# A change to a kernel

A Trainium2 kernel in raw Bass. Each change is traced through the code before it is run; then its result is given, and at the end why.

## The inputs

From the reference program:

~~~python
D_MODEL = 1024
BATCH = 1
SEQ = 128
DEPTH = 1
DEC_BATCH = 1
DEC_SEQ = 512
PAST_LEN = 128
GRID_W = 64
NA_HEADS = 8
NA_HEAD_DIM = 64
NA_WIDTH = NA_HEADS * NA_HEAD_DIM
NA_KH = 8
NA_KW = 16
NA_QB = 16
NA_KB = NA_QB + NA_KW
NA_SCALE = NA_HEAD_DIM ** -0.5
Q_BLOCK = 128
M_HEADS = 4
M_DK = 128
M_DV = 128
M_WIDTH = M_HEADS * M_DV
M_CHUNK = 128
M_SCALE = M_DK ** -0.5
M_F_BIAS_LO = 3.0
M_F_BIAS_HI = 6.0
CONV_WIDTH = 512
CONV_K = 3
D_FF = ((8 * D_MODEL // 3 + 255) // 256) * 256
N_BRANCH = 3
N_MOD = 6
EPS = 1e-6
NEG = -1e30
SPLITS = ([NA_WIDTH] * 3
          + [M_HEADS * M_DK, M_HEADS * M_DK, M_WIDTH, M_WIDTH, 2 * M_HEADS, 2 * M_HEADS]
          + [CONV_WIDTH] * 3
          + [N_BRANCH * D_MODEL])
D_IN = sum(SPLITS)
SPLIT_IDX = np.cumsum(SPLITS)[:-1].tolist()
kernel_name = 'hybrid_na_mlstm_conv_diffusion_step'
~~~

The reference program's inputs, by name, type and shape:

~~~text
x_prompt: float32 [1, 128, 1024]
x_sample: float32 [1, 512, 1024]
c: float32 [1, 1024]
cache_k: float32 [1, 1, 8, 128, 64]
cache_v: float32 [1, 1, 8, 128, 64]
state_C: float32 [1, 1, 2, 4, 128, 128]
state_n: float32 [1, 1, 2, 4, 128]
state_m: float32 [1, 1, 2, 4]
c_ctx: float32 [1024]
w_ada: float32 [1, 1024, 6144]
b_ada: float32 [1, 6144]
g_pre_mix: float32 [1, 1024]
g_post_mix: float32 [1, 1024]
g_pre_ffn: float32 [1, 1024]
g_post_ffn: float32 [1, 1024]
w_in: float32 [1, 1024, 8208]
b_gate: float32 [1, 3072]
m_b_i: float32 [1, 2, 4]
m_b_f: float32 [1, 2, 4]
na_rpb: float32 [1, 8, 15, 31]
m_norm_g: float32 [1, 512]
conv_w: float32 [1, 3, 512]
w_br_na: float32 [1, 512, 1024]
w_br_m: float32 [1, 512, 1024]
w_br_cv: float32 [1, 512, 1024]
w_out: float32 [1, 1024, 1024]
w_ffn_gate: float32 [1, 1024, 2816]
w_ffn_up: float32 [1, 1024, 2816]
w_ffn_down: float32 [1, 2816, 1024]
~~~

## The kernel

This version passes the check below. Parts that the changes do not touch are left out, as marked.

~~~python
import concourse.bass as bass
from concourse import mybir
from contextlib import ExitStack
F32 = mybir.dt.float32
F32R = mybir.dt.float32r
ALU = mybir.AluOpType
ACT = mybir.ActivationFunctionType
X = mybir.AxisListType.X
P = 128
D = 1024
KD = D // P
CTX, LAT = 128, 512
T = LAT + CTX
HT = T // 2
TT = T // P
EPS = 1e-6
HEADS, DH = 8, 64
GRID, ROWS = 64, LAT // 64
QB, KB, KW = 16, 32, 16
NQB = GRID // QB
KSTART = [min(max(j * QB - KW // 2, 0), GRID - KB) for j in range(NQB)]
SHIFT = [16 - (j * QB - KSTART[j]) for j in range(NQB)]
BTYPE = [0, 1, 1, 2]
NKEY = ROWS * KB + CTX
MH, DK = 4, 128
CH = LAT // P
RW = 36
FF = 2816
FK = FF // P
UW = 256
BIG = 1e30
ROOM = 212832
NA_SCALE = DH ** -0.5
M_SCALE = DK ** -0.5
C_NAQ, C_NAK, C_NAV, C_MQ, C_MK, C_MV, C_MO, C_MIF = 0, 512, 1024, 1536, 2048, 2560, 3072, 3584
C_CB, C_CC, C_CX, C_GATE = 3600, 4112, 4624, 5136
# ... lines 37 to 40 left out
def weight_units():
    u = []
# ... lines 43 to 53 stand in the diff
    late = {2: [[(4, i), (3, i)] for i in range(4)], 0: [[(2, i)] for i in range(4)],
            1: [[(5, i)] for i in range(4)]}
# ... lines 56 to 75 left out
UNITS = weight_units()
BLOCKS_HELD = 4
FIRST_ADA = 8
def parts_of(n):
    kind, _, kc, w = UNITS[n]
# ... lines 81 to 83 left out
BLOCKS = [(n, p) for n in range(len(UNITS)) for p in range(parts_of(n))]
BLOCK_OF = {np_: b for b, np_ in enumerate(BLOCKS)}
def block_shape(b):
# ... lines 87 to 93 stand in the diff
NA_UNITS = ([("lat", hp, j) for hp in (0, 1) for j in range(NQB)] + [("ctx", 0, 0)]
            + [("lat", hp, j) for hp in (2, 3) for j in range(NQB)] + [("ctx", 1, 0)])
ML_UNITS = []
for dr in range(2):
    for hp in range(2):
        ML_UNITS.append((CH, dr, hp, True, True))
for st in range(CH):
    for dr in range(2):
        for hp in range(2):
            ML_UNITS.append((st if dr == 0 else CH - 1 - st, dr, hp, st == 0, st == CH - 1))
# ... lines 104 to 110 stand in the diff
    def group(kind, unit, *what, bank=None):
        g = len(groups)
        groups.append(dict(kind=kind, unit=unit, what=what, eng=drain_engine(kind, what),
                           bank=g % 4 if bank is None else bank))
        plan.append(("group", g))
        return g
    def tiles(n):
        kind = UNITS[n][0]
# ... lines 119 to 122 left out
    def use(n, *parts):
        split_to(BLOCK_OF[n, parts[0]] + BLOCKS_HELD, BLOCK_OF[n, parts[0]])
        for p in parts:
            plan.append(("use", BLOCK_OF[n, p]))
    def split_to(end, now=None):
        while ahead[0] < min(end, len(BLOCKS)):
            b = ahead[0]
            if now is not None and b >= BLOCKS_HELD and is_ada(b - BLOCKS_HELD) and b - 2 > now:
                break
            plan.append(("split", ahead[0]))
            ahead[0] += 1
    held = []
    side = []
    def unit(n):
        for j, emit in enumerate(tiles(n)):
            if j % 2 == 0 and j // 2 < parts_of(n):
                use(n, j // 2)
            if UNITS[n][:2] == ("br", (1, 3)):
                plan.append(("out_split", j, j + 1))
            if UNITS[n][:2] == ("cc", 0) and j == 0:
                plan.append(("mstat",))
            if UNITS[n][:2] == ("cx", 0) and j == 0:
                plan.append(("mexp",))
            if UNITS[n][:2] == ("cx", 0) and j == 3:
                plan.append(("mcols",))
            if side:
                plan.extend(side.pop(0))
            if held:
                plan.append(held.pop())
            emit()
# ... lines 153 to 186 stand in the diff
        kind, which = UNITS[n][0], UNITS[n][1]
        if kind == "ada":
# ... lines 189 to 191 left out
        else:
            if kind == "mif":
                for s in side:
                    plan.extend(s)
# ... lines 196 to 208 stand in the diff
                    side += [[("na", 0, s)], [("na", 1, s)]]
        if kind == "cx" and which == 0:
# ... lines 211 to 245 left out
        group(k, UNIT_OF[(k, i)], f, h, bank=(4 if k == "fu" else 0) + 2 * h + f)
# ... lines 247 to 291 left out
PLAN, GROUPS, _rounds = make_plan()
# ... lines 293 to 295 left out
GROUPS_A_ROUND = 8
DRAINS_A_ROUND = 4
assert BLOCKS_HELD == 4
def drains(eng, g):
    return sum(1 for x in GROUPS[:g + 1] if x["eng"] == eng)
def last_user(bank, g):
    prev = [i for i in range(g) if GROUPS[i]["bank"] == bank]
    return prev[-1] if prev else None
# ... lines 304 to 310 stand in the diff
    kind, which = UNITS[n][:2]
    parts = [s for s in PLAN if s[0] == "part"]
# ... lines 313 to 316 left out
def origin(b):
    n, part = BLOCKS[b]
    kind, which = UNITS[n][:2]
# ... lines 320 to 325 stand in the diff
        return "w_out", 4 * which[1] + 2 * part, which[0] * 512
    if kind == "down":
        return "w_ffn_down", DOWN_FIRST[which[1]] + 2 * part, which[0] * 512
    if kind in ("fg", "fu"):
        return ("w_ffn_gate" if kind == "fg" else "w_ffn_up"), 0, which * UW + part * P
    if kind == "gate":
# ... lines 332 to 338 stand in the diff
ADA = [n for n, u in enumerate(UNITS) if u[0] == "ada"]
def ada_slot(n):
# ... lines 341 to 343 left out
for _g, _x in enumerate(GROUPS):
# ... lines 345 to 351 stand in the diff
        ctx.enter_context(nc.sbuf_tensor("whole", [P, ROOM // 4], F32))
        def at(name, shape, offset, dt=F32):
            size = 4
            for n in shape[1:]:
                size *= n
            assert offset + size <= ROOM, name
            return nc.alloc_sbuf_tensor_at(name, shape, dt, offset=base + offset)
        def chain(start, *items):
            got = []
            for name, shape, dt in items:
                got.append(at(name, shape, start, dt))
                size = 4
                for n in shape[1:]:
                    size *= n
                start += (size + 31) // 32 * 32
            return got, start
        (raw, w_hi, w_lo, h_hi, h_lo), R0 = chain(
            0, ("raw", [P, BLOCKS_HELD, 1024], F32), ("w_hi", [P, BLOCKS_HELD, 1024], F32R),
            ("w_lo", [P, BLOCKS_HELD, 1024], F32R),
            ("h_hi", [P, KD, T], F32R), ("h_lo", [P, KD, T], F32R))
        (cst, cols, mod, half_bg, cond, small, adarow, gbias, neghalf), R1 = chain(
            R0, ("cst", [P, 736], F32), ("cols", [P, NROWS], F32), ("mod", [P, 4, KD, 2], F32),
            ("half_bg", [P, 24], F32), ("cond", [P, KD, 32], F32),
            ("small", [P, 64], F32), ("adarow", [P, 2, UW], F32), ("gbias", [RW, 3], F32),
            ("neghalf", [P, 8], F32))
        ident = cst[:, 0:128]
# ... lines 378 to 392 stand in the diff
        ada0 = at("ada0", [P, FIRST_ADA, KD * UW], ROOM - FIRST_ADA * KD * UW * 4)
        (bo_hi, bo_lo, cl, cout, hsum, mnat, mcols, dec, e_sb, st_sb, kw_sb, tmp_sb, num_sb, merged, gt), _e = chain(
# ... lines 395 to 406 left out
        mo = at("mo", [P, MH, T], MQ)
# ... lines 408 to 413 left out
        (xb, xn, junk2), _e = chain(
            R1 + 20480 + 8192 + 27648, ("xb", [P, 2, D], F32), ("xn", [P, 2, D], F32), ("junk2", [P, D], F32))
        h32 = at("h32", [P, 2, KD, P], _e)
        (ff, sg, y2, yb, yb_junk), _e = chain(
            R1 + 20480 + 8192, ("ff", [P, FK, T], F32), ("sg", [P, 4, HT], F32),
            ("y2", [P, TT, 512], F32), ("yb", [P, 2, 512], F32), ("yb_junk", [P, 512], F32))
        assert _e <= ROOM
        ps = ctx.enter_context(nc.psum_tensor("ps", [P, 8, 512], F32))
        A = [ps[:, 4 + i, :] for i in range(4)]
        def sem(name):
            return ctx.enter_context(nc.semaphore(name))
        def sems(names):
            return [sem(n) for n in names.split()]
        const_in, cols_in, kc_in, gb_in = sems("const_in cols_in kc_in gb_in")
        ada_in = [sem(f"ada_in{i}") for i in range(FIRST_ADA)]
# ... lines 429 to 442 stand in the diff
            "na_sc na_add na_max na_exp na_prob na_tr na_pt na_pv na_out")
        f_neg, f_exp, f_ln, s_exp_in, s_exp, nat_rd, ms_tr, ms_rd, m_fin = sems(
            "f_neg f_exp f_ln s_exp_in s_exp nat_rd ms_tr ms_rd m_fin")
        ml_a, ml_dm, ml_e, ml_kw, ml_st, ml_b, ml_tmp, ml_c, ml_h = sems(
            "ml_a ml_dm ml_e ml_kw ml_st ml_b ml_tmp ml_c ml_h")
        conv_rd, bo_hid, bo_lod, merged_add = sems("conv_rd bo_hid bo_lod merged_add")
        mo_rd, hm_sq, hm_rstd, hm_nrm, hm_tr, hm_out = sems("mo_rd hm_sq hm_rstd hm_nrm hm_tr hm_out")
        mg_hid, mg_lod, y0_sq, y_sq, y_rstd, x1_rd = sems("mg_hid mg_lod y0_sq y_sq y_rstd x1_rd")
        x1_sq, x1_rstd, xn_rd, n2_tr, n2_ev, n2_hid, n2_lod = sems("x1_sq x1_rstd xn_rd n2_tr n2_ev n2_hid n2_lod")
        ffs_hi, ffs_lo, z0_sq, z_sq, z_rstd, fin_rd = sems("ffs_hi ffs_lo z0_sq z_sq z_rstd fin_rd")
        stored, c_out = sem("stored"), sems("c_out0 c_out1")
        block = ctx.enter_context(nc.Block())
        def half(h):
            return slice(h * HT, (h + 1) * HT)
        def tok(t):
# ... lines 458 to 464 stand in the diff
            kc, w = block_shape(b)
            return buf[:, b % BLOCKS_HELD, :].rearrange("p (k w) -> p k w", k=kc)
        def weight(buf, n, k, f=0):
# ... lines 468 to 474 stand in the diff
        def source(b, rnd=0):
# ... lines 476 to 479 left out
        def load_bias(eng, landed, hp):
            eng.dma_start(braw[:, :, :], a["rpb"][hp]).then_inc(landed, 16)
        @block.sync
        def _(sp):
            sp.dma_start(cols[:, :], a["cols"]).then_inc(cols_in, 16)
            def load(b, rnd=0):
                if b >= BLOCKS_HELD and is_ada(b - BLOCKS_HELD):
                    wait_release(sp, b - BLOCKS_HELD)
                elif b >= BLOCKS_HELD:
                    wait_lo(sp, b - BLOCKS_HELD, rnd)
                sp.dma_start(raw[:, b % BLOCKS_HELD, :], source(b, rnd)).then_inc(raw_in[b % BLOCKS_HELD], 16)
            def load_x(t):
                if t >= 2:
# ... lines 493 to 509 stand in the diff
                    with sp.Fori(0, FF_ROUNDS) as rnd:
# ... lines 511 to 553 left out
        def _(pool):
# ... lines 555 to 584 left out
            pool.wait_ge(const_in, 16)
            for step in PROGRAM:
                if step[0] == "bias0":
                    pool.wait_ge(h_lod, KD)
                    pool.wait_ge(gemm_done, gid("ada_row", (0, 3)) + 1)
                    nc.gpsimd.memset(bm[:, :, :, 256:NKEY], 0.0).then_inc(bias_zero, 1)
                    nc.gpsimd.memset(mv[:, :, :, 128:129], 1.0).then_inc(mv_ones, 1)
                    pool.dma_start(vtok[:, 9, :], a["cache_v"]).then_inc(vc_in, 16)
# ... lines 593 to 598 stand in the diff
                    if hp < 3:
# ... lines 600 to 642 left out
        def _(act):
# ... lines 644 to 676 left out
            def drain(g, rnd=0):
# ... lines 678 to 682 left out
                bank = ps[:, x["bank"], 0:HT]
                if kind == "q":
                    f, h = x["what"]
                    act.wait_ge(gemm_done, g + 1)
                    r0, r1 = (0, 5) if h == 0 else (5, ROWS)
                    v = naq[:, 2 * which + f, 0:LAT].rearrange(
                        "p (j r c) -> p j r c", j=NQB, r=ROWS)[:, :, r0:r1, ::-1]
                    src = bank[:, 0:(r1 - r0) * GRID].rearrange("p (r j c) -> p j r c", j=NQB, c=QB)
                    ins = nc.scalar.activation(v, src, ACT.Copy, scale=NA_SCALE)
                    if h == 1:
                        ins = nc.scalar.activation(naq[:, 2 * which + f, LAT:T], bank[:, HT - P:HT], ACT.Copy,
# ... lines 694 to 727 stand in the diff
                    act.wait_ge(conv_rd, 2 * which)
                    nc.scalar.activation(cu[:, f, half(h)], bank, ACT.Copy).then_inc(act_drain, 1)
                elif kind == "cb":
                    f, h = x["what"]
                    if h == 1:
                        act.wait_ge(dve_drain, drains("V", g))
                        act.wait_ge(ms_rd, 3)
                        nc.scalar.activation(bo_hi[:, 2 * which + f, :], t1[:, f, :], ACT.Copy).then_inc(bo_hid, 1)
# ... lines 736 to 774 left out
            for step in PROGRAM:
                if step[0] == "ff_loop":
                    with act.Fori(0, FF_ROUNDS) as rnd:
                        for s in FF_BODY:
                            if s[0] == "split":
                                split_hi(s[1], rnd)
                            elif s[0] == "group":
                                drain(s[1], rnd)
# ... lines 783 to 798 stand in the diff
                elif step[0] == "use":
                    n, part = BLOCKS[step[1]]
# ... lines 801 to 810 left out
                elif step[0] == "na":
                    _, sub, s = step
                    if sub == 0 and s < len(NA_UNITS):
                        lat = NA_UNITS[s][0] == "lat"
# ... lines 815 to 889 left out
        def _(dve):
# ... lines 891 to 912 left out
            def drain(g, rnd=0):
# ... lines 914 to 918 left out
                full = ps[:, x["bank"], :]
                bank = full[:, 0:HT]
                if kind in ("out", "down"):
                    c, t = x["what"]
                    cnd = 0 if t < CH else 1
                    cc = slice(c * 512, (c + 1) * 512)
                    sq, gd = ((y0_sq, y_sq), g1) if kind == "out" else ((z0_sq, z_sq), g2)
                    dst = x1[:, t, cc] if kind == "out" else yb[:, t % 2, :] if c else y2[:, t, :]
                    dve.wait_ge(sq[c], t + 1)
# ... lines 928 to 950 stand in the diff
                    dve.wait_ge(gb_in, 16)
                    link(nc.vector.tensor_scalar(ib[:, half(h)], bank[0:RW], gbias[:, 0:1], None, ALU.add))
                    nc.vector.tensor_scalar(lf[:, half(h)], bank[64:64 + RW], gbias[:, 1:2], None,
                                            ALU.add).then_inc(dve_drain, 1)
                elif kind == "cx":
                    f, h = x["what"]
                    dve.wait_ge(act_drain, drains("A", gid("cc", which, f, h)))
# ... lines 958 to 1017 left out
            for step in PROGRAM:
                if step[0] == "ff_loop":
                    with dve.Fori(0, FF_ROUNDS) as rnd:
                        for s in FF_BODY:
                            if s[0] == "split":
                                split_low(s[1], rnd)
                            elif s[0] == "group":
                                drain(s[1], rnd)
# ... lines 1026 to 1046 stand in the diff
                elif step[0] == "use":
                    n, part = BLOCKS[step[1]]
# ... lines 1049 to 1051 left out
                        branch_lo(hmt, 8)
                elif step[0] == "group":
# ... lines 1054 to 1062 stand in the diff
                        for c, sl in ((0, slice(0, LAT)), (1, slice(LAT, T))):
                            ins = nc.vector.tensor_scalar(xnt[:, k, sl], xnt[:, k, sl], mod[:, 0, k, c:c + 1],
# ... lines 1065 to 1071 left out
                elif step[0] == "na":
                    _, sub, s = step
                    if sub == 0:
# ... lines 1075 to 1086 left out
                        if s < len(NA_UNITS):
                            kind, hp, j = NA_UNITS[s]
                            b = s % 2
# ... lines 1090 to 1095 stand in the diff
                                dve.wait_ge(bias_rd, 3 * hp + BTYPE[j] + 1)
                                nc.vector.tensor_tensor(sx[:, b], ps[:, 4:6, 0:NKEY], bm[:, BTYPE[j]],
                                                        ALU.add).then_inc(na_add, 1)
                                dve.wait_ge(na_add, s + 1)
                                nc.vector.tensor_reduce(small[:, 16:18], sx[:, b], X, ALU.max, negate=True).then_inc(na_max, 1)
                            else:
                                v = sx[:, b, :, 0:256]
                                nc.vector.tensor_copy(v, ps[:, 4:6, 0:256]).then_inc(na_add, 1)
# ... lines 1104 to 1316 left out
        def _(pe):
            def bank_free(g, rnd=0):
                prev = last_user(GROUPS[g]["bank"], g)
                if prev is not None:
                    e = GROUPS[prev]["eng"]
                    pe.wait_ge(act_drain if e == "A" else dve_drain, drains(e, prev) + DRAINS_A_ROUND * rnd)
            def three(dst, wh, wl, xh, xl, first, last):
                nc.tensor.matmul(dst, wh, xh, start=first, stop=False)
                nc.tensor.matmul(dst, wh, xl, start=False, stop=False)
                return nc.tensor.matmul(dst, wl, xh, start=False, stop=last)
            def block_ready(b, rnd=0):
                if is_ada(b):
                    pe.wait_ge(raw_in[b % BLOCKS_HELD], 16 * (b // BLOCKS_HELD + 1))
                    return
                pe.wait_ge(hi_done, hi_ready(b) + BLOCKS_HELD * rnd)
                wait_lo(pe, b, rnd)
            def group(g, rnd=0):
                x = GROUPS[g]
# ... lines 1335 to 1341 stand in the diff
                        pe.wait_ge(ada_in[n], 16)
                    for o in range(2):
# ... lines 1344 to 1348 left out
                elif kind == "ada_col":
                    m = which[0]
                    rowg = next(i for i in range(g - 1, -1, -1) if GROUPS[i]["kind"] == "ada_row" and GROUPS[i]["unit"] == n)
                    pe.wait_ge(act_drain, drains("A", rowg))
# ... lines 1353 to 1355 left out
                            ins = nc.tensor.matmul(full[:, c * UW:(c + 1) * UW], sel[:, c, :], ar, start=True, stop=True)
                    else:
# ... lines 1358 to 1378 stand in the diff
                    if kind in ("fg", "fu") and which == 0:
                        pe.wait_ge(n2_lod, 3 if h == 0 else TT)
                    for k in range(UNITS[n][2]):
                        if kind == "br":
                            xh, xl = bo_hi, bo_lo
                            pe.wait_ge(bo_lod, 4 * (2, 0, 1).index(which[0]) + k + 1)
                        else:
                            xh, xl = h_hi, h_lo
                        ins = three(full[:, 0:HT], weight(w_hi, n, k, f), weight(w_lo, n, k, f), xh[:, k, half(h)], xl[:, k, half(h)],
                                    k == 0, k == UNITS[n][2] - 1)
# ... lines 1389 to 1406 stand in the diff
                if i == 0:
                    bank_free(g)
                kc = UNITS[n][2]
                dst = ps[:, GROUPS[g]["bank"], :]
                lastu = i == (1 if kind == "out" else 5)
                for k in range(kc):
                    if kind == "out":
                        kk = 4 * i + k
                        if c == 0 and t == 0:
                            pe.wait_ge(mg_lod, kk + 1)
                    else:
                        o = 6 * c + i
                        if k == 0 and o == 0:
                            pe.wait_ge(ffs_lo, t + 1)
                        elif k == 0 and t == 0:
                            pe.wait_ge(ffs_lo, TT + 2 * o)
                        kk = 4 * (o % 2) + k
                    ins = three(dst, h_hi[:, kk, tok(t)], h_lo[:, kk, tok(t)], weight(w_hi, n, k), weight(w_lo, n, k),
                                i == 0 and k == 0, lastu and k == kc - 1)
                return ins
            pe.wait_ge(const_in, 16)
            pe.wait_ge(cond_rd, 1)
            for step in PROGRAM:
                if step[0] == "ff_loop":
                    with pe.Fori(0, FF_ROUNDS) as rnd:
                        for s in FF_BODY:
                            if s[0] == "use":
                                block_ready(s[1], rnd)
# ... lines 1435 to 1451 stand in the diff
                    first_unit(step[1])
                elif step[0] == "group":
# ... lines 1454 to 1460 stand in the diff
                        n = s - 2
                        if 0 <= n < len(NA_UNITS):
                            kind, hp, j = NA_UNITS[n]
# ... lines 1464 to 1471 stand in the diff
                                    if kind == "lat":
                                        hc = slice((2 * hp + i) * DH, (2 * hp + i + 1) * DH)
                                        src = vtok[:, 2 * j + c, hc] if c < 2 else vtok[:, 9, hc]
# ... lines 1475 to 1533 left out
                elif step[0] == "ml":
# ... lines 1535 to 1550 left out
                    else:
                        pe.wait_ge(ml_st, n + 1)
# ... lines 1553 to 1559 stand in the diff
                            pr = slice(i * 129, (i + 1) * 129)
# ... lines 1561 to 1607 left out
def kernel(**inputs):
# ... lines 1609 to 1618 left out
        dst = blocks[STORED_AT[name, k0, c0]].reshape(P, kc, w)
# ... lines 1620 to 1633 left out
    first = (7 - np.arange(ROWS))[:, None] * 64 + np.arange(QB)[None, :]
# ... lines 1635 to 1644 left out
    for d in range(2):
        gb[32 * d:32 * d + MH, 0] = x["m_b_i"][0, d]
        gb[32 * d:32 * d + MH, 1] = x["m_b_f"][0, d]
        gb[32 * d:32 * d + MH, 2] = x["state_m"][0, 0, d]
# ... lines 1649 to 1655 stand in the diff
~~~

## The check

Each version is built for the chip and then run in the instruction-level simulator with its race detector on. The run must end, and the outputs must be finite and agree with the reference within bounds. A version can fail by a data race, a semaphore race, a deadlock, NaN or inf, wrong values, a read of memory that it has not written, or a refusal by the build. The simulator fills memory that was never written with NaN and refuses most reads of bytes that still belong to an earlier tile.

## Change 1, to the kernel above

~~~diff
--- before.py
+++ after.py
@@ -43,11 +43,13 @@
     ada = lambda which, i: ("ada", (which, i), KD, UW)
     for i in range(4):
         u += [ada(1, i), ada(0, i)]
+    u.append(("v", 0, KD, 512))
     for p in range(2):
-        u += [("q", p, KD, UW), ("k", p, KD, UW), ("v", p, KD, UW)]
-    for kind in ("mq", "mk", "mv"):
+        u += [("q", p, KD, UW), ("k", p, KD, UW)]
+    for kind in ("mq", "mk"):
         for p in range(2):
             u.append((kind, p, KD, UW))
+    u.append(("mv", 0, KD, 512))
     u.append(("mif", 0, KD, P))
     for p in range(2):
         u += [("cc", p, KD, UW), ("cx", p, KD, UW), ("cb", p, KD, UW)]
@@ -87,7 +89,7 @@
     kind, _, kc, w = UNITS[BLOCKS[b][0]]
     if kind in ("ada", "br"):
         return 4, UW
-    if kind in ("out", "down"):
+    if kind in ("v", "mv", "out", "down"):
         return 2, 512
     return KD, P
 UNIT_OF = {(k, w): n for n, (k, w, _, _) in enumerate(UNITS)}
@@ -104,7 +106,7 @@
 def is_ada(b):
     return UNITS[BLOCKS[b][0]][0] == "ada"
 def drain_engine(kind, what):
-    return "V" if kind in ("cx", "cb", "br", "mif", "vt", "mvt", "ada_col", "fu", "kout", "out", "down") else "A"
+    return "V" if kind in ("cx", "cb", "br", "mif", "ada_col", "fu", "kout", "out", "down") else "A"
 FIRST_DOWN = ([0, 1], [2, 3, 4])
 def make_plan():
     plan, groups = [], []
@@ -153,34 +155,24 @@
             x = groups[-1]
             if x["kind"] == "cx" and x["what"][1] == 1:
                 held.append(("conv", UNITS[n][1], x["what"][0]))
-            kind, turn = x["kind"], {"v": ("vt", 3), "mv": ("mvt", 2)}.get(x["kind"])
-            if turn and x["what"] in ((1, 0), (1, 1)):
-                for c in range(turn[1]):
-                    group(turn[0], n, x["what"][1], c)
-    plan.append(("xnorm",))
-    for n in range(FIRST_ADA):
-        if n < 4:
-            plan.extend([("xturn", 2 * n), ("xturn", 2 * n + 1)])
-        group("ada_row", n, bank=4 + n % 2)
-        if n:
-            group("ada_col", n - 1, bank=6 + (n - 1) % 2)
-        if n in (2, 4, 6):
-            plan += [("h", n // 2 - 1), ("hsplit", n // 2 - 1)]
-        if n == 2:
-            split_to(2)
-        if n == 4:
-            plan += [("use", BLOCK_OF[FIRST_ADA, q]) for q in range(2)]
-        if n in (4, 6):
-            plan.append(("first", n // 2 - 2))
-    group("ada_col", 7, bank=7)
-    plan += [("h", 3), ("hsplit", 3), ("first", 2)]
-    split_to(BLOCKS_HELD)
-    plan.append(("first", 3))
-    for f in range(2):
-        for h in range(2):
-            group("q", FIRST_ADA, f, h, bank=2 * f + h)
+    for step, t in (("xsq", 0), ("xsq", 1), ("xsq", 2), ("xturn", 0), ("xsq", 3), ("xturn", 1), ("xsq", 4),
+                    ("xturn", 2), ("xturn", 3), ("xturn", 4)):
+        plan.append((step, t))
+    for i in range(4):
+        group("ada_row", 2 * i, bank=4)
+        group("ada_row", 2 * i + 1, bank=5)
+        group("ada_col", 2 * i, bank=6)
+        group("ada_col", 2 * i + 1, bank=6)
+        plan += [("h", i), ("hsplit", i)]
+        split_to(i + 1)
+        if i:
+            plan += [("use", BLOCK_OF[FIRST_ADA, i - 1]), ("first", i - 1)]
+    plan += [("use", BLOCK_OF[FIRST_ADA, 3]), ("first", 3)]
+    for t in range(TT):
+        group("v", FIRST_ADA, t, bank=t if t < 4 else 7)
     plan.append(("kc",))
     plan.append(("bias0",))
+    plan.append(("vout",))
     n = FIRST_ADA + 1
     pending = []
     while UNITS[n][0] != "out":
@@ -196,13 +188,25 @@
                 side = []
                 group("kout", n)
                 plan.append(("na_end",))
-            unit(n)
+            if kind == "mv":
+                for t in range(TT):
+                    for j in range(4):
+                        if t == 0:
+                            use(n, j)
+                        if side and j % 2 == 0:
+                            plan.extend(side.pop(0))
+                        if j < 3:
+                            plan.append(("part", "mv", 0, t, j))
+                        else:
+                            group("mv", n, t)
+            else:
+                unit(n)
             while pending:
                 last = UNITS[n][:2] == ("br", (1, 3))
                 if last:
                     plan.append(("out_split", 4, 8))
                 group("ada_col", pending.pop(0), bank=7 if last else None)
-        if kind == "v":
+        if kind == "k":
             if which == 0:
                 N = len(NA_UNITS)
                 for s in range(N + 2):
@@ -304,7 +308,11 @@
 def release_of(b):
     n, p = BLOCKS[b]
     by_column = block_shape(b) == (KD, P)
-    mine = [g for g, x in enumerate(GROUPS) if x["unit"] == n and x["kind"] not in ("ada_col", "vt", "mvt", "kout")
+    if n == FIRST_ADA and p < 3:
+        return "first", p + 1
+    if UNITS[n][0] == "mv" and p < 3:
+        return "part", 1 + [s for s in PLAN if s[0] == "part"].index(("part", "mv", 0, TT - 1, p))
+    mine = [g for g, x in enumerate(GROUPS) if x["unit"] == n and x["kind"] not in ("ada_col", "kout")
             and (not by_column or x["what"][0] == p)]
     if mine:
         return "gemm", max(mine) + 1
@@ -320,6 +328,8 @@
     k0, c0 = 0, 0
     if kind == "ada":
         return "w_ada", 4 * part, which[0] * D + which[1] * UW
+    if kind in ("v", "mv"):
+        return "w_in", 2 * part, C_NAV if kind == "v" else C_MV
     if kind == "br":
         return ("w_br_na", "w_br_m", "w_br_cv")[which[0]], 0, which[1] * UW
     if kind == "out":
@@ -332,7 +342,7 @@
         return "w_in", 0, C_GATE + which[0] * D + which[1] * UW + part * P
     if kind == "mif":
         return "w_in", 0, C_MIF
-    return "w_in", 0, dict(q=C_NAQ, k=C_NAK, v=C_NAV, mq=C_MQ, mk=C_MK, mv=C_MV, mo=C_MO, cc=C_CC, cx=C_CX,
+    return "w_in", 0, dict(q=C_NAQ, k=C_NAK, mq=C_MQ, mk=C_MK, mo=C_MO, cc=C_CC, cx=C_CX,
                            cb=C_CB)[kind] + which * UW + part * P
 STORED = list(dict.fromkeys(origin(b) for b in range(len(BLOCKS))))
 STORED_AT = {o: i for i, o in enumerate(STORED)}
@@ -345,7 +355,7 @@
     LAST[(_x["kind"], UNITS[_x["unit"]][1] if _x["kind"] not in ("kout",) else 0, _x["what"])] = _g
 def gid(kind, which, *what):
     return LAST[(kind, which, what)]
-def program(nc, a, out):
+def program(nc, a, out, vline):
     ctx = ExitStack()
     with ctx:
         base = (nc.sbuf_base + 31) // 32 * 32
@@ -378,15 +388,16 @@
         mask_m = cst[:, 128:384].rearrange("p (d t) -> p d t", d=2)
         mask_na = cst[:, 384:480].rearrange("p (y k) -> p y k", y=3)
         sel = cst[:, 480:736].rearrange("p (c m) -> p c m", c=2)
-        (naq, nak, vtok, kct, vg, bm, braw, sx, pt), _e = chain(
+        (naq, nak, vtok, kct, bm, braw, sx, pt), _e = chain(
             R1, ("naq", [P, 4, T], F32), ("nak", [P, 4, T], F32), ("vtok", [P, 10, 512], F32),
-            ("kct", [P, 4, CTX], F32), ("vg", [P, 9, P], F32), ("bm", [P, 3, 2, NKEY], F32),
+            ("kct", [P, 4, CTX], F32), ("bm", [P, 3, 2, NKEY], F32),
             ("braw", [P, 2, 512], F32), ("sx", [P, 2, 2, NKEY], F32), ("pt", [P, 2, 2, NKEY], F32))
         MQ = ROOM - 10240 * 3 - 10336
         assert _e <= MQ, _e
         (mq, mk, mv, att), _ = chain(
             MQ, ("mq", [P, MH, T], F32), ("mk", [P, MH, T], F32), ("mv", [P, TT, MH, 129], F32),
             ("att", [P, 4, T], F32))
+        vst = at("vst", [P, CH, 512], _e - 2 * 6144)
         xt = at("xt", [P, TT, D], R1)
         xnt = at("xnt", [P, KD, T], R1 + 20480)
         junk = at("junk", [P, D], R1 + 40960 + 2048)
@@ -429,14 +440,15 @@
         x_in = [sem(f"x_in{t}") for t in range(TT)]
         raw_in = [sem(f"raw_in{i}") for i in range(BLOCKS_HELD)]
         vc_in, br0_in, br_in, state_in = sems("vc_in br0_in br_in state_in")
+        v_out, v_in = sems("v_out v_in")
         bc1_in, bc2_in = sems("bc1_in bc2_in")
         xb_in = sems("xb_in0 xb_in1")
         hi_done, lo_done = sems("hi_done lo_done")
-        gemm_done, part_done, act_drain, dve_drain = sems("gemm_done part_done act_drain dve_drain")
+        gemm_done, part_done, first_done, act_drain, dve_drain = sems("gemm_done part_done first_done act_drain dve_drain")
         act_order, dve_order, pool_order = sems("act_order dve_order pool_order")
         cond_zero, cond_rd = sems("cond_zero cond_rd")
-        x_sq, x_rstd, x_nrm, xl_tr, xc_tr = sems("x_sq x_rstd x_nrm xl_tr xc_tr")
-        xt_dve, xt_act, xc_dve = sems("xt_dve xt_act xc_dve")
+        x_sq, x_rstd, x_nrm, x_tr = sems("x_sq x_rstd x_nrm x_tr")
+        xt_dve, xt_act = sems("xt_dve xt_act")
         mod_in, h_aff, h_hid, h_lod = sems("mod_in h_aff h_hid h_lod")
         bias_rd, bias_zero, mv_ones = sems("bias_rd bias_zero mv_ones")
         na_sc, na_add, na_max, na_exp, na_prob, na_tr, na_pt, na_pv, na_out = sems(
@@ -458,7 +470,7 @@
             return slice(t * P, (t + 1) * P)
         def wait_release(eng, b, rnd=0):
             kind, value = RELEASE[b]
-            eng.wait_ge(gemm_done if kind == "gemm" else part_done, value + GROUPS_A_ROUND * rnd)
+            eng.wait_ge(dict(gemm=gemm_done, part=part_done, first=first_done)[kind], value + GROUPS_A_ROUND * rnd)
         def wait_lo(eng, b, rnd=0):
             eng.wait_ge(lo_done, hi_ready(b) + BLOCKS_HELD * rnd)
         def block_of(buf, b):
@@ -468,7 +480,7 @@
             kind = UNITS[n][0]
             if kind == "br":
                 return block_of(buf, BLOCK_OF[n, 0])[:, k, f * P:(f + 1) * P]
-            if kind in ("ada", "out", "down"):
+            if kind in ("ada", "v", "mv", "out", "down"):
                 per = block_shape(BLOCK_OF[n, 0])[0]
                 return block_of(buf, BLOCK_OF[n, k // per])[:, k % per, :]
             return block_of(buf, BLOCK_OF[n, f])[:, k, :]
@@ -493,17 +505,15 @@
                     sp.wait_ge(x1_rd, t - 1)
                 src = a["x_sample"][0, tok(t), :] if t < CH else a["x_prompt"][0]
                 sp.dma_start(xb[:, t % 2, :], src).then_inc(xb_in[t % 2], 16)
-            sp.dma_start(cst[:, :], a["consts"]).then_inc(const_in, 16)
             for t in range(TT):
                 src = a["x_sample"][0, tok(t), :] if t < CH else a["x_prompt"][0]
                 sp.dma_start(xt[:, t, :], src).then_inc(x_in[t], 16)
-            for i in range(FIRST_ADA):
-                if i == 3:
-                    load(0)
-                    load(1)
-                sp.dma_start(ada0[:, i, :], a["w_first"][i]).then_inc(ada_in[i], 16)
-            load(2)
-            load(3)
+                if t == 0:
+                    sp.dma_start(cst[:, :], a["consts"]).then_inc(const_in, 16)
+            for i in range(4):
+                for j in (2 * i, 2 * i + 1):
+                    sp.dma_start(ada0[:, j, :], a["w_first"][j]).then_inc(ada_in[j], 16)
+                load(i)
             sp.dma_start(kct[:, :, :], a["cache_k"]).then_inc(kc_in, 16)
             for step in PROGRAM:
                 if step[0] == "ff_loop":
@@ -593,6 +603,16 @@
                     bias(0)
                     pool.wait_ge(bias_rd, 3)
                     load_bias(pool, br_in, 1)
+                elif step[0] == "vout":
+                    for t in range(CH):
+                        pool.wait_ge(act_drain, drains("A", gid("v", 0, t)))
+                        pool.dma_start(vline[tok(t), :], vst[:, t, :]).then_inc(v_out, 16)
+                    pool.wait_ge(v_out, 16 * CH)
+                    for j in range(NQB):
+                        for c in range(2):
+                            src = bass.AP(vline.tensor, (4 * c * GRID + KSTART[j]) * 512,
+                                          [[GRID * 512, 4], [512, KB], [1, 512]])
+                            pool.dma_start(vtok[:, 2 * j + c, :], src).then_inc(v_in, 16)
                 elif step[0] == "na" and step[1] == 1 and step[2] in (1, 5, 10):
                     hp = {1: 1, 5: 2, 10: 3}[step[2]]
                     bias(hp)
@@ -694,34 +714,20 @@
                                                    scale=NA_SCALE)
                     ins.then_inc(act_drain, 1)
                 elif kind == "v":
-                    f, h = x["what"]
+                    t, = x["what"]
                     act.wait_ge(gemm_done, g + 1)
-                    if f == 1:
-                        act.wait_ge(gemm_done, gid("vt", which, 0, 2) + 1)
-                    elif which == 1:
-                        act.wait_ge(gemm_done, gid("vt", 0, 1, 2) + 1)
-                    r0, r1 = (0, 5) if h == 0 else (5, ROWS)
-                    flat = vg[:, 0:8, :].rearrange("p a b -> p (a b)")
-                    for j in range(NQB):
-                        ins = nc.scalar.activation(
-                            flat[:, (j * ROWS + r0) * KB:(j * ROWS + r1) * KB].rearrange("p (r k) -> p r k", k=KB),
-                            bank[:, 0:(r1 - r0) * GRID].rearrange("p (r c) -> p r c", c=GRID)[
-                                :, :, KSTART[j]:KSTART[j] + KB], ACT.Copy)
-                    if h == 1:
-                        ins = nc.scalar.activation(vg[:, 8, :], bank[:, HT - P:HT], ACT.Copy)
-                    ins.then_inc(act_drain, 1)
+                    dst = vst[:, t, :] if t < CH else vtok[:, 8, :]
+                    nc.scalar.activation(dst, ps[:, x["bank"], :], ACT.Copy).then_inc(act_drain, 1)
                 elif kind in ("mq", "k", "mk"):
                     dst, sc = dict(mq=(mq, M_SCALE), k=(nak, 1.0), mk=(mk, 1.0))[kind]
                     f, h = x["what"]
                     act.wait_ge(gemm_done, g + 1)
                     nc.scalar.activation(dst[:, 2 * which + f, half(h)], bank, ACT.Copy, scale=sc).then_inc(act_drain, 1)
                 elif kind == "mv":
-                    f, h = x["what"]
+                    t, = x["what"]
                     act.wait_ge(gemm_done, g + 1)
-                    if f == 1:
-                        act.wait_ge(gemm_done, gid("mvt", which, 0, 1) + 1)
-                    v = vg[:, 0:TT, :].rearrange("p a b -> p (a b)")
-                    nc.scalar.activation(v[:, half(h)], bank, ACT.Copy).then_inc(act_drain, 1)
+                    nc.scalar.activation(mv[:, t, :, 0:128], ps[:, x["bank"], :].rearrange("p (h d) -> p h d", h=MH),
+                                         ACT.Copy).then_inc(act_drain, 1)
                 elif kind == "cc":
                     f, h = x["what"]
                     act.wait_ge(gemm_done, g + 1)
@@ -783,16 +789,17 @@
                 elif step[0] == "split":
                     if not is_ada(step[1]):
                         split_hi(step[1])
-                elif step[0] == "xnorm":
-                    for t in range(TT):
-                        act.wait_ge(x_in[t], 16)
-                        nc.scalar.activation(junk[:, :], xt[:, t, :], ACT.Square,
-                                             accum_out=small[:, t:t + 1]).then_inc(x_sq, 1)
-                        act.wait_ge(x_sq, t + 1)
-                elif step[0] == "xturn" and step[1] % 2:
-                    k = step[1]
-                    act.wait_ge(xl_tr, k + 1)
-                    nc.scalar.activation(xnt[:, k, 0:LAT], ps[:, 1, :], ACT.Copy).then_inc(xt_act, 1)
+                elif step[0] == "xsq":
+                    t = step[1]
+                    act.wait_ge(x_in[t], 16)
+                    nc.scalar.activation(junk[:, :], xt[:, t, :], ACT.Square,
+                                         accum_out=small[:, t:t + 1]).then_inc(x_sq, 1)
+                    act.wait_ge(x_sq, t + 1)
+                elif step[0] == "xturn":
+                    t = step[1]
+                    act.wait_ge(x_tr, 2 * t + 1)
+                    nc.scalar.activation(xnt[:, 0:4, tok(t)], ps[:, 2 * (t % 2), :].rearrange("p (k c) -> p k c", k=4),
+                                         ACT.Copy).then_inc(xt_act, 1)
                 elif step[0] == "down_unit":
                     if step[1] < 11:
                         ff_hi(step[1] + 1)
@@ -928,23 +935,7 @@
                     nc.vector.tensor_tensor(dst, full, gd[:, cnd, cc], ALU.mult).then_inc(dve_drain, 1)
                     return
                 dve.wait_ge(gemm_done, g + 1 + GROUPS_A_ROUND * rnd)
-                if kind == "vt":
-                    f, c = x["what"]
-                    ft = 2 * which + f
-                    if c < 2:
-                        nc.vector.tensor_copy(vtok[:, 4 * c:4 * c + 4, tok(ft)],
-                                              full.rearrange("p (a b) -> p a b", a=4)).then_inc(dve_drain, 1)
-                    else:
-                        nc.vector.tensor_copy(vtok[:, 8, tok(ft)], full[:, 0:P]).then_inc(dve_drain, 1)
-                elif kind == "mvt":
-                    f, c = x["what"]
-                    ft = 2 * which + f
-                    if c == 0:
-                        nc.vector.tensor_copy(mv[:, 0:CH, ft, 0:128],
-                                              full.rearrange("p (a b) -> p a b", a=4)).then_inc(dve_drain, 1)
-                    else:
-                        nc.vector.tensor_copy(mv[:, CH, ft, 0:128], full[:, 0:P]).then_inc(dve_drain, 1)
-                elif kind == "kout":
+                if kind == "kout":
                     nc.vector.tensor_copy(sx[:, 0, :, :].rearrange("p a k -> p (a k)")[:, 0:512], full).then_inc(dve_drain, 1)
                 elif kind == "mif":
                     f, h = x["what"]
@@ -1026,21 +1017,16 @@
                 elif step[0] == "split":
                     if not is_ada(step[1]):
                         split_low(step[1])
-                elif step[0] == "xnorm":
-                    for t in range(TT):
-                        dve.wait_ge(x_rstd, t + 1)
-                        nc.vector.tensor_scalar(xt[:, t, :], xt[:, t, :], small[:, 8 + t:9 + t], None,
-                                                ALU.mult).then_inc(x_nrm, 1)
+                elif step[0] == "xsq":
+                    t = step[1]
+                    dve.wait_ge(x_rstd, t + 1)
+                    nc.vector.tensor_scalar(xt[:, t, :], xt[:, t, :], small[:, 8 + t:9 + t], None,
+                                            ALU.mult).then_inc(x_nrm, 1)
                 elif step[0] == "xturn":
-                    k = step[1]
-                    if k % 2 == 0:
-                        dve.wait_ge(xl_tr, k + 1)
-                        nc.vector.tensor_copy(xnt[:, k, 0:LAT], ps[:, 0, :]).then_inc(xt_dve, 1)
-                    if k % 4 == 3:
-                        i = k // 4
-                        dve.wait_ge(xc_tr, i + 1)
-                        nc.vector.tensor_copy(xnt[:, 4 * i:4 * i + 4, LAT:T],
-                                              ps[:, 2 + i, :].rearrange("p (a b) -> p a b", a=4)).then_inc(xc_dve, 1)
+                    t = step[1]
+                    dve.wait_ge(x_tr, 2 * t + 2)
+                    nc.vector.tensor_copy(xnt[:, 4:8, tok(t)], ps[:, 2 * (t % 2) + 1, :].rearrange("p (k c) -> p k c", k=4)
+                                          ).then_inc(xt_dve, 1)
                 elif step[0] == "down_unit":
                     if step[1] < 11:
                         ff_lo(step[1] + 1)
@@ -1054,9 +1040,10 @@
                     drain(step[1])
                 elif step[0] == "h":
                     i = step[1]
-                    dve.wait_ge(xt_act, i + 1)
-                    dve.wait_ge(xt_dve, i + 1)
-                    dve.wait_ge(xc_dve, i // 2 + 1)
+                    if i < 2:
+                        dve.wait_ge(xt_act, TT)
+                    else:
+                        dve.wait_ge(xt_dve, TT)
                     dve.wait_ge(mod_in, i + 1)
                     dve.wait_ge(dve_drain, drains("V", gid("ada_col", (0, i))))
                     for k in (2 * i, 2 * i + 1):
@@ -1090,6 +1077,8 @@
                             dve.wait_ge(na_sc, s + 1)
                             if s >= 2:
                                 dve.wait_ge(na_tr, s - 1)
+                            else:
+                                dve.wait_ge(v_out, 16 * CH)
                             if kind == "lat":
                                 if s == 0:
                                     dve.wait_ge(bias_zero, 1)
@@ -1335,7 +1324,7 @@
                 kind, n, what = x["kind"], x["unit"], x["what"]
                 which = UNITS[n][1]
                 full = ps[:, x["bank"], :]
-                if kind not in ("out", "down"):
+                if kind not in ("out", "down", "mv"):
                     bank_free(g, rnd)
                 if kind == "ada_row":
                     if n < FIRST_ADA:
@@ -1358,21 +1347,14 @@
                         for k in range(2):
                             ins = nc.tensor.matmul(full[:, 2 * k:2 * k + 2], ar[:, k * P:(k + 1) * P], sel[:, :, 0],
                                                    start=True, stop=True)
-                elif kind == "vt":
-                    f, c = what
-                    pe.wait_ge(act_drain, drains("A", gid("v", which, f, 1)))
-                    for i in range(4 if c < 2 else 1):
-                        ins = nc.tensor.transpose(full[:, i * P:(i + 1) * P], vg[:, 4 * c + i, :], ident)
-                elif kind == "mvt":
-                    f, c = what
-                    pe.wait_ge(act_drain, drains("A", gid("mv", which, f, 1)))
-                    for i in range(4 if c == 0 else 1):
-                        ins = nc.tensor.transpose(full[:, i * P:(i + 1) * P], vg[:, 4 * c + i, :], ident)
                 elif kind == "kout":
                     for i in range(4):
                         ins = nc.tensor.transpose(full[:, i * P:(i + 1) * P], nak[:, i, LAT:T], ident)
                 elif kind in ("out", "down"):
                     part(kind, what[0], what[1], 1 if kind == "out" else 5).then_inc(gemm_done, 1)
+                    return
+                elif kind == "mv":
+                    mv_part(what[0], 3).then_inc(gemm_done, 1)
                     return
                 else:
                     f, h = what
@@ -1389,18 +1371,27 @@
                 ins.then_inc(gemm_done, 1)
             def first_unit(i):
                 if i == 0:
-                    pe.wait_ge(xt_dve, 4)
-                    pe.wait_ge(xt_act, 4)
-                    pe.wait_ge(xc_dve, 2)
+                    pe.wait_ge(xt_dve, TT)
+                    pe.wait_ge(xt_act, TT)
                 n = FIRST_ADA
                 for k in (2 * i, 2 * i + 1):
                     pe.wait_ge(h_lod, k + 1)
-                    for f in range(2):
-                        for h in range(2):
-                            ins = three(ps[:, 2 * f + h, 0:HT], weight(w_hi, n, k, f), weight(w_lo, n, k, f),
-                                        h_hi[:, k, half(h)], h_lo[:, k, half(h)], k == 0, k == KD - 1)
-                            if k == KD - 1:
-                                ins.then_inc(gemm_done, 1)
+                    for t in range(TT):
+                        ins = three(ps[:, t if t < 4 else 7, :], h_hi[:, k, tok(t)], h_lo[:, k, tok(t)],
+                                    weight(w_hi, n, k), weight(w_lo, n, k), k == 0, k == KD - 1)
+                        if k == KD - 1:
+                            ins.then_inc(gemm_done, 1)
+                if i < 3:
+                    ins.then_inc(first_done, 1)
+            def mv_part(t, j):
+                n = UNIT_OF[("mv", 0)]
+                g = gid("mv", 0, t)
+                if j == 0:
+                    bank_free(g)
+                for k in (2 * j, 2 * j + 1):
+                    ins = three(ps[:, GROUPS[g]["bank"], :], h_hi[:, k, tok(t)], h_lo[:, k, tok(t)],
+                                weight(w_hi, n, k), weight(w_lo, n, k), k == 0, k == KD - 1)
+                return ins
             def part(kind, c, t, i):
                 n = UNIT_OF[(kind, (c, i, ROUND[t]) if kind == "out" else (c, i))]
                 g = gid(kind, (c, 1, ROUND[t]) if kind == "out" else (c, 5), c, t)
@@ -1435,17 +1426,16 @@
                             elif s[0] == "group":
                                 group(s[1], rnd)
                 elif step[0] == "xturn":
-                    k = step[1]
-                    if k == 0:
-                        pe.wait_ge(x_nrm, TT)
-                    if k >= 2:
-                        pe.wait_ge(xt_act if k % 2 else xt_dve, k // 2)
-                    for t in range(CH):
-                        ins = nc.tensor.transpose(ps[:, k % 2, t * P:(t + 1) * P], xt[:, t, tok(k)], ident)
-                    ins.then_inc(xl_tr, 1)
-                    ins = nc.tensor.transpose(ps[:, 2 + k // 4, (k % 4) * P:(k % 4 + 1) * P], xt[:, CH, tok(k)], ident)
-                    if k % 4 == 3:
-                        ins.then_inc(xc_tr, 1)
+                    t = step[1]
+                    pe.wait_ge(x_nrm, t + 1)
+                    if t >= 2:
+                        pe.wait_ge(xt_act, t - 1)
+                        pe.wait_ge(xt_dve, t - 1)
+                    for hh in range(2):
+                        for kk in range(4):
+                            ins = nc.tensor.transpose(ps[:, 2 * (t % 2) + hh, kk * P:(kk + 1) * P],
+                                                      xt[:, t, tok(4 * hh + kk)], ident)
+                        ins.then_inc(x_tr, 1)
                 elif step[0] == "use":
                     block_ready(step[1])
                 elif step[0] == "first":
@@ -1454,7 +1444,7 @@
                     if GROUPS[step[1]]["unit"] != FIRST_ADA:
                         group(step[1])
                 elif step[0] == "part":
-                    part(*step[1:]).then_inc(part_done, 1)
+                    (mv_part(*step[3:]) if step[1] == "mv" else part(*step[1:])).then_inc(part_done, 1)
                 elif step[0] == "na":
                     _, sub, s = step
                     if sub == 0:
@@ -1464,8 +1454,8 @@
                             pe.wait_ge(na_pt, n + 1)
                             if n == 0:
                                 pe.wait_ge(vc_in, 16)
-                            last_v = gid("vt", 0 if (hp < 2 if kind == "lat" else hp == 0) else 1, 1, 2)
-                            pe.wait_ge(dve_drain, drains("V", last_v))
+                                pe.wait_ge(v_in, 16 * 2 * NQB)
+                                pe.wait_ge(act_drain, drains("A", gid("v", 0, CH)))
                             for c in range(3 if kind == "lat" else 2):
                                 for i in range(2):
                                     dst = A[3][64 * i:64 * i + 64, :]
@@ -1553,7 +1543,7 @@
                         pe.wait_ge(ml_kw, n + 1)
                         if n == 0:
                             pe.wait_ge(mv_ones, 1)
-                            pe.wait_ge(dve_drain, drains("V", gid("mvt", 1, 1, 1)))
+                            pe.wait_ge(act_drain, drains("A", gid("mv", 0, TT - 1)))
                         for i in range(2):
                             hd = 2 * hp + i
                             r = dr * 4 + hd
@@ -1649,7 +1639,8 @@
     given["gbias"] = gb
     nc = bacc.Bacc("TRN2", target_bir_lowering=False, num_devices=1)
     a = {n: nc.dram_tensor("in_" + n, v.shape, F32, kind="ExternalInput").ap() for n, v in given.items()}
+    vline = nc.dram_tensor("vline", (LAT, 512), F32).ap()
     out = {n: nc.dram_tensor("out_" + n, shape, F32, kind="ExternalOutput").ap() for n, shape in _OUTS.items()}
-    program(nc, a, out)
+    program(nc, a, out, vline)
     r = run_bass_kernel_spmd(nc, [{"in_" + n: v for n, v in given.items()}], core_ids=[0])
     return tuple(r.results[0]["out_" + n] for n in _OUTS)
~~~

### Trace

1. The hunks, in order.
- Units: one `("v", 0, KD, 512)` becomes unit 8 = `FIRST_ADA`; `mv` becomes one 512-wide unit.
- `block_shape`: `v`, `mv` give `(2, 512)`.
- `drain_engine`: `vt`, `mvt` dropped.
- Plan head: `xsq`/`xturn` per token tile; `ada_row` banks 4, 5; both `ada_col` bank 6; `v` banks 0 to 3 and 7; `vout`.
- Plan loop: `mv` parts; `na` side list starts at `k`.
- `release_of`, `wait_release`: `first_done`, `part_done`.
- `origin`, `weight`: `2 * part` row blocks.
- SBUF: `vg` removed, `vst` at `_e - 2 * 6144`.
- Semaphores `v_out v_in first_done x_tr`.
- SP load order; Pool `vout` through DRAM `vline`.
- ACT, DVE, PE: new drains, `xsq`, `xturn`, `h`, `first_unit`, `mv_part`, waits in `na` and `ml`.
- Host: `vline`.

2. Block counts. A `v` unit holds 8 × 512 columns, a block 2 × 512 = 1024, so four parts are needed, and the plan asks for `BLOCK_OF[FIRST_ADA, 3]`. The body of `parts_of` is left out. `source` now receives 0 to 3 for the `v` blocks, as `load(i)` implies.

3. Which `_e` places `vst`? The second chain reads `(mq, mk, mv, att), _ = chain(`, so `_e` is still the end of `pt`. `sx` and `pt` are 2·2·384·4 = 6144 bytes each, since `NKEY` = 8·32 + 128 = 384. `vst` starts at `sx` and is 4·512·4 = 8192 bytes: all of `sx` and the first 2048 bytes of `pt`. Offsets from `R1`: `naq` 0, `nak` 10240, `vtok` 20480, `kct` 40960, `bm` 43008, `braw` 52224, `sx` 56320, `pt` 62464. `vst` spans 56320 to 64512. `xt` (0 to 20480), `xnt` (20480 to 40960) and `junk` (43008 to 47104) lie clear of it.

4. `vst` against `sx` and `pt`. ACT writes `vst[:, t, :]` after `gemm_done`; Pool reads it after `act_drain`, adding 16 to `v_out` four times. The first `sx` writes, s = 0 and 1, follow `dve.wait_ge(v_out, 16 * CH)`, the full 64. The `pt` writer is left out; it consumes the transposes counted by `na_tr`, which depend on the `sx` written after that wait. The overlap is ordered through `v_out`.

5. The DRAM round trip. `pool.wait_ge(v_out, 16 * CH)` precedes the reads of `vline`, the completion wait that the Trainium skill (DMA: Bandwidth & Descriptors) requires between a writing and a reading DMA. For j = 3, c = 1, `KSTART` = 32, the start row is 256 + 32 = 288 and the last row 288 + 192 + 31 = 511: in bounds and written. Partition order is r·32 + key, as in the old `vg` layout; slot `2 * j + c` matches the PE read. `v_in` is awaited only at 128. The destination `vtok` aliases `xnt`; `bias0` precedes on Pool with `h_lod >= KD`. `vtok[:, 8, :]` is written by ACT after the last `v` matmul, itself after `h_lod >= 8`.

6. `xturn`. t = 0 fills banks 0, 1, `x_tr` 1, 2; t = 2 waits `xt_act`, `xt_dve` ≥ 1 and reuses them; t = 4 waits ≥ 3. ACT reads the even bank at `2t + 1`, DVE the odd bank at `2t + 2`: different banks. Queue order: ACT runs xsq 0, 1, 2, xturn 0; `x_nrm` 1 needs only `x_sq` 1, so no cycle forms. Pool's `x_rstd` lines are left out. Step `h` waits on ACT's chunks 0 to 3 for i < 2 and DVE's chunks 4 to 7 otherwise, each at 5.

7. `first_unit`. Banks 0 to 3 open after both `xt` counts reach 5. Bank 7 has no earlier group now, both `ada_col` sitting in bank 6. Groups 0 to 15 increment `gemm_done`, with `("first", 3)` after group 15, so the five increments at k = 7 give 17 to 21 = g + 1. `first_done` reaches 1, 2, 3; block 3 releases on gemm 21. Bank 7 then stays unread until ACT drains t = 4. Scores use banks 4 and 5, PV uses `A[3]` = bank 7 after `act_drain` of `gid("v", 0, CH)`. Bank 6's `na` use is left out.

8. Two `ada_col` groups in bank 6. `ada_col` is drained by `"V"`, and `bank_free` makes the second wait `dve_drain` of the first. Is every reader of the bank counted by that? The units are `ada(1, i), ada(0, i)`; step `h` waits both `mod_in >= i + 1` and `dve_drain` of `(0, i)`. The drain lines are left out. The passing code already reused bank 6 through the same `bank_free`, with groups in other banks between; now the reuse is adjacent, still behind that wait. `adarow` has two slots: row 2i + 2 is drained by ACT after its matmul, which follows col 2i on PE; the Trainium skill (TensorE: Matmul & The Clock Gate) states that matmuls complete in program order, which covers the slot.

9. `mv` parts. Blocks b to b + 3 fill all four slots. At `use(n, 1)`, `split_to(b + 5, b + 1)` plans the split of block b + 4, the `mif` block, into slot b % 4, during t = 0. Its writers wait for the release of b, `("part", "mv", 0, 4, 0)`, the 13th `part_done`. That split stands in ACT's and DVE's queues before the drain of `mv` t = 0. Does PE need either engine to reach part (4, 0)? `mv_part(4, 0)` calls `bank_free(g)`; the five groups take consecutive indices, bank `g % 4`, so t = 4 reuses the bank of t = 0 and waits on `act_drain` of t = 0.

10. Following that cycle. `use` calls `split_to(BLOCK + BLOCKS_HELD, BLOCK)`, so `use(n, 0)` splits up to b + 3, and `use(n, 1)` sets `end` = b + 5 with `ahead` = b + 4. The break fires only when `is_ada(b - BLOCKS_HELD)`, false for an `mv` block, so `("split", b + 4)` is appended; j = 2, 3 add b + 5, b + 6. ACT executes `split_hi(b + 4)` in program order. Its body is left out, but it overwrites `w_hi` slot b % 4, read by PE through t = 4, and the diff extends `release_of` for these blocks; SP's `load` waits only `wait_lo`, so the release wait falls on the split. ACT blocks until part (4, 0) completes; part (4, 0) needs ACT's drain of t = 0, queued behind the split. The `na` side steps between the parts also need ACT and DVE, which blocks PE earlier still: `side.pop(0)` runs at (0, 2) if the list is not empty. It holds 2·12 = 24 entries from `k` 0; q1, k1, mq ×2, mk ×2 pop four each, 24, so it is empty. The cycle through bank reuse remains alone.

11. Any escape? Lines 211 to 245 are left out, and the printed `use` is unchanged. No group is inserted between the `mv` groups, so t = 0 and t = 4 share a bank. In the `v` head the same trap is avoided by five banks and `split_to(i + 1)`; `mv` has neither. If `split_hi` lacked the release wait, the overwrite would race with PE's reads instead.

12. Remaining waits: `ml` waits `act_drain` of `mv` t = 4, covering all five drains; `mv_ones` touches column 128 only. Neither is reached.

13. Weighing. Steps 3 to 8 close on printed waits. Steps 9 to 11 give a cycle independent of timing: ACT at the split of block b + 4 waits for `part_done` 13, PE at `mv_part(4, 0)` waits for ACT's later drain. The forecast is a hang in the `mv` unit; a reordering of the plan in the omitted lines is the main way out.

Verdict before the run: it deadlocks (chance of passing: 17 in 100).

### Result

The version deadlocked.

~~~text
DeadlockException: Deadlock detected!
simulate(): machine quiescent with 35 timeline(s) still parked — deadlock:
  core 0 I-1066: parked on SemWait { wait: SyncWait { sync_type: semaphore, id: 134, ant_name: Some("part_done"), wait_mode: sem_ge_imm, wait_value: Some(13), wait_reg: None }, receive_overhead_ns: 8 }
  core 0 I-196: parked on SemWait { wait: SyncWait { sync_type: semaphore, id: 132, ant_name: Some("lo_done"), wait_mode: sem_ge_imm, wait_value: Some(25), wait_reg: None }, receive_overhead_ns: 0 }
  core 0 I-2437: parked on SemWait { wait: SyncWait { sync_type: semaphore, id: 131, ant_name: Some("hi_done"), wait_mode: sem_ge_imm, wait_value: Some(25), wait_reg: None }, receive_overhead_ns: 7 }
  core 0 I-5506: parked on SemWait { wait: SyncWait { sync_type: semaphore, id: 162, ant_name: Some("na_pt"), wait_mode: sem_ge_imm, wait_value: Some(12), wait_reg: None }, receive_overhead_ns: 29 }
[cut]
~~~

## Trying a fix

Steps 9 and 10 found it: `use(n, 1)` plans the 25th split, which waits `part_done` 13, during t = 0. `hi_done` 25 and `lo_done` 25 follow. The side list holds 40 entries, not 24, so PE parks earlier, on `na_pt` 12 at s = 13.

~~~diff
--- before.py
+++ after.py
@@ -193,5 +193,9 @@
                     for j in range(4):
                         if t == 0:
-                            use(n, j)
+                            if j == 0:
+                                split_to(BLOCK_OF[n, 0] + BLOCKS_HELD, BLOCK_OF[n, 0])
+                            plan.append(("use", BLOCK_OF[n, j]))
+                        elif t == TT - 1:
+                            split_to(BLOCK_OF[n, j] + BLOCKS_HELD, BLOCK_OF[n, j])
                         if side and j % 2 == 0:
                             plan.extend(side.pop(0))
~~~

At t = 0 only the four `mv` blocks are split. The next three splits come at t = 4, j = 1, 2, 3, each after the part counted 13, 14 or 15, with all earlier drains and `na` steps ahead of them. Block and split totals stay the same. The remaining risk is a later fault that the hang hid, such as the shifted `g % 4` banks or code in the left-out lines. Chance of passing: 82 in 100.

The patched version passed the check.

The pass confirms that the hang is gone and that no fault behind it shows; the patched version was not run on a chip. The patch cures the cycle and keeps the change whole. It gives up only look-ahead into slots that were not yet free. "At t = 0 only the four `mv` blocks are split" is false: blocks 20 to 22 are split one each by the last three `use` calls of `mk`, and only block 23 is left.

## Why change 1 failed

The rule comes from the code: a split must not be queued on an engine ahead of work of that engine that PE needs before it can free the split's slot. In `unit(n)` the same look-ahead is safe for column blocks, because the groups releasing a block are planned before the next `use`. `mv` needs all four of its blocks until t = 4.

The cycle closes through the side steps. Of the 40 entries, 24 are popped before `mv`, so the pop at t = 1, j = 0 is `("na", 0, 13)`, with n = 11 in `pe.wait_ge(na_pt, n + 1)`. The producer is not printed and likely sits behind the split on ACT or on DVE, whose half of the split waits for `hi_done` 25. PE therefore never reaches part (4, 0).

A chip would hang too (not run): the Trainium skill (Debugging Trainium Hangs) lists unsatisfiable semaphore waits as a cause.

The trace in hindsight. Steps 9 and 10 found the faulty split and its wait, but closed the cycle through the bank wait in `mv_part(4, 0)`, a real wait that PE never reaches in this run. Step 10 is false in its count of `side`: "2·12 = 24 entries" and "so it is empty". `NA_UNITS` has 8 + 1 + 8 + 1 = 18 entries, `side` holds 2·20 = 40, and 16 remain. Its closing sentence, that the cycle through bank reuse remains alone, falls with the count. Step 13's "PE at `mv_part(4, 0)`" is false: PE likely parks at t = 1. The bank shared by t = 0 and t = 4 stays in the patched version and is harmless once the split follows part (4, 0). Its "Steps 3 to 8 close on printed waits" is false too: steps 4, 6, 7 and 8 each name lines that are left out. Steps 2 and 10 rested on left-out bodies; the message confirms the wait on 13. Nothing in lines 211 to 245 broke the cycle.

To carry over. When a loop keeps all ring slots of a weight unit in use until its last trip, check that no look-ahead split into those slots is queued ahead of work that PE needs from the same engine before the release. Count the interleaved side steps from the list that defines them.
